# A change to a kernel

A Trainium2 kernel in Tile for eight cores. Each change is traced through the code before it is run; then its result is given, and at the end why.

## The reference

~~~python
import math
import jax, jax.numpy as jnp
from jax import lax
import numpy as np
D_MODEL = 2048
BATCH = 1
SEQ = 512
DEPTH = 2
D_FOURIER = D_MODEL // 4
FOURIER_GROUP = 128
N_FOURIER_GROUPS = D_FOURIER // FOURIER_GROUP
D_DIFF = D_MODEL // 2
DIFF_HEAD_DIM = 128
DIFF_HALF_DIM = DIFF_HEAD_DIM // 2
N_DIFF_HEADS = D_DIFF // DIFF_HEAD_DIM
D_GMLP = D_MODEL - D_FOURIER - D_DIFF
GMLP_GROUP = 128
N_GMLP_GROUPS = D_GMLP // GMLP_GROUP
CHUNK = 128
SPLIT_SIZES = (D_FOURIER, D_FOURIER, D_DIFF, D_DIFF, D_DIFF, D_DIFF, D_GMLP, D_GMLP, D_GMLP)
D_IN = sum(SPLIT_SIZES)
N_BUCKETS = 32
MAX_DISTANCE = 128
Q_BLOCK = 128
EPS = 1e-6
kernel_name = "hybrid_fourier_diffattn_sgu_encoder"
def rms_norm(x, g):
    xf = x.astype(jnp.float32)
    y = xf * lax.rsqrt(jnp.mean(xf * xf, axis=-1, keepdims=True) + EPS)
    return (y * g.astype(jnp.float32)).astype(x.dtype)
def t5_bucket(rel):
    nb = N_BUCKETS // 2
    ret = (rel > 0).astype(jnp.int32) * nb
    n = jnp.abs(rel)
    max_exact = nb // 2
    nf = jnp.maximum(n, 1).astype(jnp.float32)
    large = max_exact + (jnp.log(nf / max_exact) / math.log(MAX_DISTANCE / max_exact)
                         * (nb - max_exact)).astype(jnp.int32)
    large = jnp.minimum(large, nb - 1)
    return ret + jnp.where(n < max_exact, n, large)
def fourier_mix(xa, w_f):
    b, s, _ = xa.shape
    xg = xa.astype(jnp.float32).reshape(b, s, N_FOURIER_GROUPS, FOURIER_GROUP)
    f = jnp.fft.fft2(xg, axes=(1, 3), norm="ortho").real
    f = f.reshape(b, s, D_FOURIER).astype(xa.dtype)
    return f @ w_f
def diff_attention(q, k, v, rel_bias, lam, out_gain, lambda_init):
    b, s, _ = q.shape
    scale = DIFF_HALF_DIM ** -0.5
    q = q.reshape(b, s, N_DIFF_HEADS, 2, DIFF_HALF_DIM) * scale
    k = k.reshape(b, s, N_DIFF_HEADS, 2, DIFF_HALF_DIM)
    v = v.reshape(b, s, N_DIFF_HEADS, DIFF_HEAD_DIM)
    n_blocks = s // Q_BLOCK
    qb = q.reshape(b, n_blocks, Q_BLOCK, N_DIFF_HEADS, 2, DIFF_HALF_DIM).transpose(1, 0, 2, 3, 4, 5)
    starts = jnp.arange(n_blocks, dtype=jnp.int32) * Q_BLOCK
    k_pos = jnp.arange(s, dtype=jnp.int32)
    def block(args):
        q_blk, start = args
        logits = jnp.einsum('bqhcd,bkhcd->bhcqk', q_blk, k,
                            preferred_element_type=jnp.float32)
        q_pos = start + jnp.arange(Q_BLOCK, dtype=jnp.int32)
        bucket = t5_bucket(k_pos[None, :] - q_pos[:, None])
        bias = jnp.take(rel_bias, bucket, axis=0).astype(jnp.float32).transpose(2, 0, 1)
        p = jax.nn.softmax(logits + bias[None, :, None], axis=-1)
        w = p[:, :, 0] - lam * p[:, :, 1]
        return jnp.einsum('bhqk,bkhd->bqhd', w.astype(v.dtype), v)
    o = lax.map(block, (qb, starts))
    o = o.transpose(1, 0, 2, 3, 4).reshape(b, s, N_DIFF_HEADS, DIFF_HEAD_DIM)
    o = rms_norm(o, out_gain.reshape(N_DIFF_HEADS, DIFF_HEAD_DIM)) * (1.0 - lambda_init)
    return o.reshape(b, s, D_DIFF)
def spatial_gating(u, v, v_gain, w_s, b_s):
    b, s, _ = u.shape
    vg = rms_norm(v.reshape(b, s, N_GMLP_GROUPS, GMLP_GROUP),
                  v_gain.reshape(N_GMLP_GROUPS, GMLP_GROUP))
    vg = vg.reshape(b, s // CHUNK, CHUNK, N_GMLP_GROUPS, GMLP_GROUP)
    mixed = jnp.einsum('gpq,bnqgc->bnpgc', w_s, vg) + b_s.T[None, None, :, :, None]
    return u * mixed.reshape(b, s, D_GMLP)
def setup_float32(seed: int = 0) -> dict:
    key = jax.random.key(0)
    ks = jax.random.split(key, 13)
    nrm = jax.random.normal
    x = nrm(ks[0], (BATCH, SEQ, D_MODEL), jnp.float32)
    w_in = nrm(ks[1], (DEPTH, D_MODEL, D_IN), jnp.float32) * D_MODEL ** -0.5
    pre_gain = 1.0 + 0.02 * nrm(ks[2], (DEPTH, D_MODEL), jnp.float32)
    post_gain = 1.0 + 0.02 * nrm(ks[3], (DEPTH, D_MODEL), jnp.float32)
    w_fourier = nrm(ks[4], (DEPTH, D_FOURIER, D_FOURIER), jnp.float32) * D_FOURIER ** -0.5
    lambda_qk = 0.1 * nrm(ks[5], (DEPTH, 4, DIFF_HALF_DIM), jnp.float32)
    diff_out_gain = 1.0 + 0.02 * nrm(ks[6], (DEPTH, D_DIFF), jnp.float32)
    sg_v_gain = 1.0 + 0.02 * nrm(ks[7], (DEPTH, D_GMLP), jnp.float32)
    w_spatial = nrm(ks[8], (DEPTH, N_GMLP_GROUPS, CHUNK, CHUNK), jnp.float32) * CHUNK ** -0.5
    b_spatial = 1.0 + 0.02 * nrm(ks[9], (DEPTH, N_GMLP_GROUPS, CHUNK), jnp.float32)
    w_out = nrm(ks[10], (DEPTH, D_MODEL, D_MODEL), jnp.float32) * D_MODEL ** -0.5
    rel_bias = 0.5 * nrm(ks[11], (N_BUCKETS, N_DIFF_HEADS), jnp.float32)
    return {"x": x, "w_in": w_in, "pre_gain": pre_gain, "post_gain": post_gain,
            "w_fourier": w_fourier, "lambda_qk": lambda_qk, "diff_out_gain": diff_out_gain,
            "sg_v_gain": sg_v_gain, "w_spatial": w_spatial, "b_spatial": b_spatial,
            "w_out": w_out, "rel_bias": rel_bias}
def reference_float32(x, w_in, pre_gain, post_gain, w_fourier, lambda_qk, diff_out_gain,
              sg_v_gain, w_spatial, b_spatial, w_out, rel_bias):
    split_points = [int(o) for o in np.cumsum(SPLIT_SIZES)[:-1]]
    for l in range(DEPTH):
        lambda_init = 0.8 - 0.6 * math.exp(-0.3 * l)
        h = rms_norm(x, pre_gain[l])
        proj = h @ w_in[l]
        a_in, a_gate, q, k, v, b_gate, u, v_sg, c_gate = jnp.split(proj, split_points, axis=-1)
        y_a = fourier_mix(a_in, w_fourier[l])
        lq = lambda_qk[l].astype(jnp.float32)
        lam = jnp.exp(jnp.sum(lq[0] * lq[1])) - jnp.exp(jnp.sum(lq[2] * lq[3])) + lambda_init
        y_b = diff_attention(q, k, v, rel_bias, lam, diff_out_gain[l], lambda_init)
        y_c = spatial_gating(u, v_sg, sg_v_gain[l], w_spatial[l], b_spatial[l])
        y = jnp.concatenate([y_a * jax.nn.silu(a_gate),
                             y_b * jax.nn.silu(b_gate),
                             y_c * jax.nn.silu(c_gate)], axis=-1) @ w_out[l]
        x = x + rms_norm(y, post_gain[l])
    return x
_drawn_inputs = setup_float32
def setup_float32(seed=0):
    import zlib
    import numpy as np
    out = dict(_drawn_inputs(seed))
    spreads = {}
    factors = {}
    for name, (base, spread) in spreads.items():
        noise = np.random.default_rng([zlib.crc32(name.encode()), seed]).standard_normal(out[name].shape)
        drawn = base * np.exp(spread * noise) if base else spread * noise
        out[name] = __import__('jax').numpy.asarray(drawn.astype(out[name].dtype))
    for name, factor in factors.items():
        out[name] = (out[name] * factor).astype(out[name].dtype)
    return out
def setup_inputs():
    return {k: jnp.asarray(v).astype(jnp.bfloat16) for k, v in setup_float32(0).items()}
def reference(**inputs):
    out = reference_float32(**{k: v.astype(jnp.float32) for k, v in inputs.items()})
    return jax.tree.map(lambda v: v.astype(jnp.bfloat16), out)
~~~

## The kernel

This version passes the check below. Parts that the changes do not touch are left out, as marked.

~~~python
import math
import numpy as np
import ml_dtypes
import concourse.bass as bass
from concourse import mybir
BF = mybir.dt.bfloat16
F32 = mybir.dt.float32
ACT = mybir.ActivationFunctionType
ALU = mybir.AluOpType
AX = mybir.AxisListType
GROUPS = [list(range(8))]
EPS = 1e-6
def input_shard_spec():
    return {}
def _consts():
# ... lines 16 to 20 left out
    rel = np.arange(1024) - 511
# ... lines 22 to 26 left out
    kc = np.concatenate([np.eye(128), cs[0], cs[1]], 1).astype(bf)
    oh = onehot[:32].astype(bf)
# ... lines 29 to 34 left out
    dft = np.stack([c, sn]).transpose(2, 0, 1, 3).reshape(128, 4096).astype(bf)
    return kc, oh, dft, selb.reshape(24, 384)
def kernel(tc, ins, outs):
    nc = tc.nc
    kc_np, oh_np, dft_np, selb_np = _consts()
    kc_d = nc.inline_tensor(kc_np, name="kconst")
# ... lines 41 to 44 left out
    gpid = nc.gpsimd.partition_id()
    x = ins["x"]
    w_in, w_out = ins["w_in"], ins["w_out"]
    with (
        tc.sbuf_pool(name="const", bufs=1) as cp,
        tc.sbuf_pool(name="work", bufs=2) as wp,
        tc.psum_pool(name="ps", bufs=1) as pp,
        tc.tile_pool(name="dram", bufs=1, space=bass.MemoryType.DRAM) as dp,
    ):
# ... lines 54 to 69 stand in the diff
        for l in range(2):
            share = {"vu1": "wq0", "g21": "wtk0", "bg1": "wk0"}
            W.append({n: ct([128, 16, 256 if n == "tk" else 128], BF, f"w{n}{l}", tag=share.get(f"{n}{l}"))
# ... lines 73 to 80 stand in the diff
        hold = []
        def pace(d, n):
            if len(paced) >= n:
                behind(d, paced[-n])
            while hold:
                behind(d, hold.pop())
            paced.append(d)
# ... lines 88 to 93 left out
        def load_w(l, names):
            w = W[l]
            for n in names:
                if n in ("q", "k", "bg"):
                    load_cols(w[n], l, pid * 128 + {"q": 1024, "k": 2048, "bg": 4096}[n], 128)
                elif n == "tk":
                    v = w_in[l].rearrange("(t p) c -> p t c", p=128)
                    for h in range(2):
                        k = slice(h * 8, h * 8 + 8)
                        pace(nc.sync.dma_start(out=w[n][:, k, 0:128], in_=v[:, k, bass.ds(pid * 128 + 3072, 128)]), 4 - 2 * l)
                        pace(nc.sync.dma_start(out=w[n][:, k, 128:192], in_=v[:, k, bass.ds(pid * 64, 64)]), 4 - 2 * l)
                        pace(nc.sync.dma_start(out=w[n][:, k, 192:256], in_=v[:, k, bass.ds(pid * 64 + 5632, 64)]), 4 - 2 * l)
                elif n == "vu":
                    load_cols(w[n][:, :, 0:64], l, oth * 64 + 5632, 64)
                    load_cols(w[n][:, :, 64:128], l, pid * 64 + 5120, 64)
                else:
                    load_cols(w[n][:, :, 0:64], l, pid * 64 + 512, 64)
                    load_cols(w[n][:, :, 64:128], l, pid * 64 + 6144, 64)
        def load_wo(l):
            o = w_out[l]
            col = bass.ds(pid * 256, 256)
# ... lines 115 to 132 stand in the diff
        stg2 = ct([6, 128], BF, "stg2")
        oh = ct([32, 1024], BF, "oh", tag="fin")
        gq.dma_start(out=oh[:], in_=oh_d[:, :])
        gq.dma_start(out=stg2[0:2, :], in_=ins["pre_gain"][1].rearrange("(k p) -> k p", p=128)[bass.ds(gpid * 2, 2), :])
        gq.dma_start(out=stg2[2:4, :], in_=ins["post_gain"][0].rearrange("(k p) -> k p", p=128)[bass.ds(gpid * 2, 2), :])
        gq.dma_start(out=stg2[4:6, :], in_=ins["diff_out_gain"][:, bass.ds(gpid * 128, 128)])
        wf = ct([128, 2, 4, 64], BF, "wf")
        ws = ct([128, 2, 128], BF, "ws")
        bsr = ct([1, 2, 128], BF, "bsr")
        vgain = ct([128, 2, 64], BF, "vgain")
        pg1 = ct([128, 256], BF, "pg1")
        selb = ct([24, 3, 128], F32, "selb")
        gq.dma_start(out=selb[:], in_=selb_d[:, :].rearrange("p (n c) -> p n c", n=3))
        def small_loads(l):
            gq.dma_start(out=wf[:, l], in_=ins["w_fourier"][l].rearrange("(g p) c -> p g c", p=128)[:, :, bass.ds(gpid * 64, 64)])
            gq.dma_start(out=ws[:, l, :], in_=ins["w_spatial"][l, bass.ds(gpid // 2, 1), :, :].rearrange("a p q -> p (a q)"))
            gq.dma_start(out=bsr[:, l, :], in_=ins["b_spatial"][l, bass.ds(gpid // 2, 1), :])
            gq.dma_start(out=vgain[:, l, :], in_=ins["sg_v_gain"][l, bass.ds(gpid * 64, 64)].partition_broadcast(128))
        ones_bf = ct([128, 128], BF, "ones_bf")
        nc.vector.memset(ones_bf[:], 1.0)
        ones_f = ct([128, 128], F32, "ones_f")
# ... lines 154 to 161 left out
        identf = ct([128, 128], F32, "identf")
        nc.vector.tensor_copy(identf[:], ident)
        pvp = pmm((128, 16), BF)
        nc.tensor.transpose(pvp[:], stg[:], ident[0:16, 0:16])
        pv = ct([128, 22], F32, "pv")
        nc.vector.tensor_copy(pv[:, 0:16], pvp[:])
        def rsq(out, in_, scale):
            nc.scalar.activation(out, in_, ACT.Ln, scale=scale, bias=epst[0:in_.shape[0], :])
            nc.scalar.activation(out, out, ACT.Exp, scale=-0.5)
        rtok = [ct([128, 4], F32, f"rtok{l}") for l in range(2)]
        rbc = [ct([128, 512], F32, f"rbc{l}") for l in range(2)]
        xT = [ct([128, 16, 256], BF, f"xT{s}") for s in range(2)]
        hg = [ct([128, 8, 2, 256], BF, f"hg{s}", tag=f"xT{s}") for s in range(2)]
# ... lines 175 to 219 stand in the diff
            inc = cc.remote_dma_broadcast_einops(dst, src, remote_sem=cc.sems[i], repeat=pat)
            cc.wait_inc(cc.sems[i], inc, acquire=[dst])
        ov = outs[0][0].rearrange("(t p) (r f) -> p t r f", p=128, r=8)
        qT, kT, v, a, vs, vg, vu, gt, uvg, sown, yg, tk = ({} for _ in range(12))
# ... lines 224 to 234 left out
        def feat(n, l, s, mid=None):
            ps = pmm((128, 256))
            for k in range(16):
                if mid and k in mid:
                    mid[k]()
                nc.tensor.matmul(ps[:], W[l][n][:, k, :], hT(l, k, s), start=(k == 0), stop=(k == 15))
            return ps
        def sl(s):
            return slice(s * 256, (s + 1) * 256)
        def p_k(l, s, mid=None):
            ps = feat("k", l, s, mid)
# ... lines 246 to 249 left out
        def p_tok(l, s):
            for t in (2 * s, 2 * s + 1):
                ps = pmm((128, 256))
                o = (t % 2) * 128
                for k in range(16):
                    nc.tensor.matmul(ps[:], hT(l, k, s)[:, o:o + 128], W[l]["tk"][:, k, :], start=(k == 0), stop=(k == 15))
                rt = rtok[l][:, t:t + 1]
                nc.vector.tensor_scalar(tk[l][:, t, :], ps[:], rt, None, op0=ALU.mult)
# ... lines 258 to 262 left out
        X = {}
        def op(name, eng, dur, deps, fn, alloc=(), free=(), lat=None, dma=0.0, boost=0.0):
            assert name not in ops, name
            ops[name] = dict(name=name, eng=eng, dur=dur, deps=list(deps), fn=fn, alloc=list(alloc), free=list(free),
                             lat=0.2 if lat is None else lat, dma=dma, boost=boost)
            return name
        def schedule():
            prio = {}
            users = {n: [] for n in ops}
            for n, o in ops.items():
                for d in o["deps"]:
                    users[d].append(n)
            for n in reversed(list(ops)):
# ... lines 276 to 282 stand in the diff
            out = []
            while left:
                best = {}
                for n, o in left.items():
                    if any(d not in fin for d in o["deps"]):
# ... lines 288 to 294 left out
                    for tag, keys in want.items():
                        for x in range(len(keys)):
                            at = len(live[tag]) + x - SLOTS[tag]
# ... lines 298 to 327 left out
        def psn(key, tag="mm", shape=(128, 256), dt=F32):
            X[key] = pmm(shape, dt, tag)
            return X[key]
        NM = 0.1315
        def feat_ops(n, l, s, deps):
            key = f"{n}{l}{s}"
            for h in range(2):
                def fn(h=h):
                    if h == 0:
# ... lines 337 to 351 stand in the diff
                key = f"tok{l}{t}"
                for h in range(2):
                    def fn(h=h, key=key, o=(t % 2) * 128):
                        if h == 0:
# ... lines 356 to 369 stand in the diff
                nc.scalar.activation(X["sqo" + L][:], vu[l][0:64, sl(s)], ACT.Square)
            op("sqo" + L, "ACT", .31, ["vuev" + L], sqo_)
            def jv_():
                for t in (2 * s, 2 * s + 1):
                    jv = wp.tile([128, 64], BF, name="jv")
                    nc.vector.scalar_tensor_tensor(jv[:], vs[l][:, t, :], 1.0, vs[l][:, t, :], op0=ALU.mult, op1=ALU.mult, accum_out=sown[l][:, t:t + 1])
# ... lines 376 to 388 left out
        def gate_ops(l, s, h):
            L = f"{l}{s}{h}"
            n = ("g2", "bg")[h]
            g = gt[l][:, s, h, :]
            key = feat_ops(n, l, s, [f"hg{s}", f"ssp{s}"] if l else [])
            def ev():
# ... lines 395 to 401 stand in the diff
                nc.scalar.activation(xc[:], xc[:], ACT.Exp, scale=-1.0)
                nc.scalar.activation(xc[:], xc[:], ACT.Ln, bias=1.0)
                nc.scalar.activation(X["sg" + L][:], xc[:], ACT.Exp, scale=-1.0)
            op("gex" + L, "ACT", 1.2, ["gev" + L], ex, alloc=[("sg", "sg" + L)], free=["xc" + L])
            def g2_():
                nc.vector.tensor_tensor(g, g, X["sg" + L][:], op=ALU.mult)
# ... lines 408 to 410 left out
        def attn_ops(l, i):
            s, u = i // 2, i % 2
            L = f"{l}{i}"
            qs = slice(i * 128, (i + 1) * 128)
            def qk_():
                for c in range(2):
# ... lines 417 to 423 stand in the diff
                    if c == 0:
# ... lines 425 to 431 stand in the diff
                    (nl, nm), (p, sm) = X["nl" + L], X["p" + L]
                    nc.scalar.activation(p[:, c, :], nl[:, c, :], ACT.Exp, bias=nm[:, c:c + 1], scale=-1.0, accum_out=sm[:, c:c + 1])
                op(f"ex{L}{c}", "ACT", .71, [f"ttr{L}{c}"] + ([f"ex{L}0"] if c else []), ex, alloc=[] if c else [("p", "p" + L)], free=["nl" + L] if c else [])
            def dg_():
                sm = X["p" + L][1]
                nc.vector.reciprocal(sm[:], sm[:])
# ... lines 438 to 444 stand in the diff
                for kb in range(4):
                    for c in range(2):
                        nc.tensor.matmul(w[:, kb, :], p[:, c, kb * 128:(kb + 1) * 128], dg[:, c, :], start=(c == 0), stop=(c == 1))
            op("wt" + L, "PE", .53, ["dg" + L], wt_, alloc=[("lg", "wt" + L)], free=["p" + L, "dg" + L])
            def wts_():
                X["wts" + L] = wp.tile([128, 4, 128], BF, name="wts")
                nc.scalar.copy(X["wts" + L][:], X["wt" + L][:])
            op("wts" + L, "ACT", .48, ["wt" + L], wts_, alloc=[("wts", "wts" + L)], free=["wt" + L])
            def pv_():
                if u == 0:
# ... lines 455 to 461 stand in the diff
            def yac_():
                p = psn("yac" + L)
                for r in range(8):
                    nc.tensor.matmul(p[0:64, :], pq[l][:, r, :], uvg[l][:, r, sl(s)], start=(r == 0), stop=(r == 7))
                for u in range(2):
# ... lines 467 to 473 stand in the diff
            op("yacv" + L, "DVE", .34, ["yacp" + L, f"gg{L}0"], yacv, free=["yac" + L])
            pvs = [f"pv{l}{2 * s + u}" for u in range(2)]
            def sqb_():
                X["sqb" + L] = wp.tile([128, 256], BF, name="sqb")
                nc.scalar.activation(X["sqb" + L][:], X["o" + L][:], ACT.Square)
            op("sqb" + L, "ACT", .27, pvs, sqb_, free=["o" + L])
            def so_():
                nc.tensor.matmul(psn("bso" + L)[:], ones_bf[:], X["sqb" + L][:], start=True, stop=True)
            op("bso" + L, "PE", .14, ["sqb" + L], so_, alloc=[("mm", "bso" + L)])
# ... lines 483 to 489 stand in the diff
            op("ro" + L, "ACT", .82, ["bso" + L], ro_, free=["bso" + L])
            def yb_():
                X["ybt" + L] = wp.tile([128, 256], BF, name="yb")
                INS["yb", l, s] = nc.vector.tensor_tensor(X["ybt" + L][:], X["og" + L][:], X["ro" + L][:], op=ALU.mult)
            op("ybv" + L, "DVE", .34, ["og" + L, "ro" + L], yb_)
        def out_ops(l, s):
            L = f"{l}{s}"
            tag = "lg" if (l, s) == (1, 1) else "z"
            for h in range(2):
                for j in range(2):
                    def fn(h=h, j=j):
                        js = slice(j * 128, (j + 1) * 128)
                        if h == 0:
                            psn(f"z{L}{j}", tag)
                        for r in range(8):
# ... lines 505 to 511 stand in the diff
            x1s = lambda j: x1[:, j, sl(s)]
            def alloc_():
                if ("sq", s) not in X:
                    X["sq", s] = wp.tile([128, 2, 2, 256], BF, name="sqz", tag="sqz", bufs=2)
                return X["sq", s]
            for j in range(2):
                op(f"zsq{s}{j}", "ACT", .27, [f"out{L}1{j}"], lambda j=j: nc.scalar.activation(alloc_()[:, 0, j, :], X[f"z{L}{j}"][:], ACT.Square))
                op(f"zx{s}{j}", "DVE", .34, [f"out{L}1{j}", "resid"], lambda j=j: nc.vector.tensor_tensor(alloc_()[:, 1, j, :], X[f"z{L}{j}"][:], x1s(j), op=ALU.mult))
            def b_():
# ... lines 521 to 527 stand in the diff
            op(f"s1{s}", "DVE", .33, [f"stp{s}"], s1_, free=[f"stp{s}"])
        def chain2_ops(s):
            L = f"0{s}"
            def c1():
                nc.tensor.matmul(psn(f"rzp{s}")[:], selb[:, 0, :], ST[s][:], start=True, stop=True)
            op(f"rzp{s}", "PE", .6, [f"st{s}"], c1, alloc=[("mm", f"rzp{s}")])
# ... lines 534 to 571 left out
            op(f"rtok{s}", "DVE", .07, [f"rtp{s}"], lambda: nc.vector.tensor_copy(rtok[1][:, 2 * s:2 * s + 2], X[f"rtp{s}"][:]), free=[f"rtp{s}"])
            for j in range(2):
                def tr(j=j):
                    p = psn(f"xt{s}{j}")
                    for u in range(2):
                        t = 2 * s + u
                        nc.tensor.transpose(p[:, u * 128:(u + 1) * 128], x1[:, j, t * 128:(t + 1) * 128], identf[:])
                op(f"xt{s}{j}", "PE", .27, [f"x1{s}"], tr, alloc=[("mm", f"xt{s}{j}")])
                op(f"x1t{s}{j}", "DVE", .34, [f"xt{s}{j}", "x1tfree"], lambda j=j: nc.vector.tensor_copy(
                    x1t[:, 2 * s:2 * s + 2, j * 128:(j + 1) * 128], X[f"xt{s}{j}"][:].rearrange("p (t f) -> p t f", t=2)), free=[f"xt{s}{j}"])
        SZ = [wp.tile([128, 2], F32, name=f"sz{s}", bufs=1) for s in range(2)]
        RZT = [wp.tile([128, 2], F32, name=f"rzt{s}", bufs=1) for s in range(2)]
        fin = [ct([128, 2, 256], BF, f"fin{s}") for s in range(2)]
# ... lines 585 to 590 left out
        def fin_ops(s, us, dep):
            n = us.stop - us.start
            r = RZT[s][:, us]
            key = f"{s}{us.start}"
# ... lines 595 to 605 left out
        def opened(name, outs_, stream, after):
            def fn():
# ... lines 608 to 612 left out
        def send(name, dep, opening, i, dst, src, dma, pat="R p f -> S p R f", wait=0.7):
            return op(name, "Pool", .05, [dep, opening], lambda: bc(CC["cc"], i, dst(), src(), pat), dma=dma, lat=wait)
        uv = {}
        def uv_ops(l, last):
            def d_():
                p = psn(f"uv{l}", shape=(128, 512))
# ... lines 619 to 625 stand in the diff
            op(f"uvc{l}", "DVE", .6, [f"dft{l}"], c_, free=[f"uv{l}"])
            o = opened(f"u{l}", lambda: [uvg[l][:]], "u", last)
            send(f"u{l}", f"uvc{l}", o, 0, lambda: uvg[l][:], lambda: uv[l][:], 2.91)
            return [closed(f"u{l}", [f"u{l}"])]
# ... lines 630 to 634 left out
        def ccoll_ops(s, last):
# ... lines 636 to 639 left out
            o = opened(f"c{s}", outs_, s, last)
            send(f"st{s}", f"s1{s}", o, 0, lambda: ST[s][:], lambda: X["s1", s][:], .07, pat="R p f -> S (R p) f", wait=.5)
            chain2_ops(s)
            send(f"hg{s}", f"xg{s}", o, 1, hgv, lambda: X["xg", s][:].rearrange("p j f -> p (j f)"), 2.91)
# ... lines 644 to 723 stand in the diff
                    if i == 0:
                        hold.append(INS[hold_])
                    load_wo(1) if n == "wo" else load_w(1, [n])
                    if i == len(l_) - 1:
# ... lines 728 to 731 left out
        for s in range(2):
            q_ops(0, s)
            vu_ops(0, s)
            gate_ops(0, s, 0)
            gate_ops(0, s, 1)
# ... lines 737 to 748 stand in the diff
        chain_ops(0)
        last = ccoll_ops(0, last)
        loads(["s10"], ("s1", 0), ["vu"])
        loads(["xg0"], ("xg", 0), ["g2"])
# ... lines 753 to 801 left out
~~~

## The check

Each version is built for the chip and then run in the instruction-level simulator with its race detector on. The run must end, and the outputs must be finite and agree with the reference within bounds. A version can fail by a data race, a semaphore race, a deadlock, NaN or inf, wrong values, a read of memory that it has not written, or a refusal by the build. The simulator fills memory that was never written with NaN and refuses most reads of bytes that still belong to an earlier tile. Tile gives a tile its slot at its first write; tiles of one tag take their slots in the order in which the code first writes them, while other ready work may be reordered; a deadlock over slots is found when the kernel is built.

## Change 1, to the kernel above

~~~diff
--- before.py
+++ after.py
@@ -54,16 +54,16 @@
         def ct(shape, dt, name, tag=None, bufs=1):
             return cp.tile(shape, dt, name=name, tag=tag or name, bufs=bufs)
         def pmm(shape=(128, 512), dt=F32, tag="mm"):
-            return pp.tile(list(shape), dt, name="p" + tag, tag=tag, bufs={"mm": 3, "lg": 2, "z": 2}[tag])
+            return pp.tile(list(shape), dt, name="p" + tag, tag=tag, bufs={"mm": 3, "lg": 2, "z": 2, "o": 1}[tag])
         kc = ct([128, 384], BF, "kc")
         stg = ct([16, 128], BF, "stg")
+        nc.scalar.dma_start(out=kc[:], in_=kc_d[:, :])
         nc.scalar.dma_start(out=stg[:], in_=ins["pre_gain"][0].rearrange("(k p) -> k p", p=128))
-        nc.scalar.dma_start(out=kc[:], in_=kc_d[:, :])
         nc.scalar.preload_act_table_set("natural_log_exp_and_others")
         ident = kc[:, 0:128]
         xt = ct([128, 4, 2048], BF, "xt", tag="big")
         xv = x[0].rearrange("(t p) d -> p t d", p=128)
-        for t in range(2):
+        for t in range(4):
             nc.sync.dma_start(out=xt[:, t, :], in_=xv[:, t, :])
         pid = nc.sync.partition_id()
         W, Wo = [], []
@@ -73,8 +73,6 @@
                       for n in ("k", "tk", "q", "vu", "g2", "bg")})
             Wo.append(ct([128, 2, 8, 256], BF, f"wo{l}"))
         dft = ct([128, 2, 4, 512], BF, "dft")
-        def load_x(t):
-            pace(nc.sync.dma_start(out=xt[:, t, :], in_=xv[:, t, :]), 4)
         paced = []
         def behind(d, other):
             tc.add_manual_dep(d.ins, other.ins.name, mybir.DependencyInfo(mybir.DependencyClass.Sync, mybir.DependencyReason.DATA), reason="pace")
@@ -115,18 +113,15 @@
             pace(nc.sync.dma_start(out=Wo[l][0:64, 0, :, :], in_=o[0:512, :].rearrange("(r p) c -> p r c", p=64)[:, :, col]), 4 - 2 * l)
             pace(nc.sync.dma_start(out=Wo[l][64:128, 0, :, :], in_=o[1536:2048, :].rearrange("(r p) c -> p r c", p=64)[:, :, col]), 4 - 2 * l)
             pace(nc.sync.dma_start(out=Wo[l][:, 1, :, :], in_=o[512:1536, :].rearrange("(r p) c -> p r c", p=128)[:, :, col]), 4 - 2 * l)
-        load_w(0, ["k"])
-        load_x(2)
-        load_x(3)
         lqk = ct([128, 2, 4, 64], BF, "lqk")
         xown = ct([128, 4, 256], BF, "xown", tag="x1t")
-        load_w(0, ["tk", "q"])
-        nc.sync.dma_start(out=lqk[:], in_=ins["lambda_qk"][:, :, :].partition_broadcast(128))
+        load_w(0, ["k", "tk", "q"])
         nc.sync.dma_start(out=xown[:], in_=xv[:, :, bass.ds(pid * 256, 256)])
         for h in range(2):
             pace(nc.sync.dma_start(out=dft[:, h], in_=dft_d[:, h * 2048:h * 2048 + 2048].rearrange("p (t s) -> p t s", t=4)), 4)
         load_w(0, ["vu", "g2", "bg"])
         load_wo(0)
+        nc.scalar.dma_start(out=lqk[:], in_=ins["lambda_qk"][:, :, :].partition_broadcast(128))
         relb = ct([32, 1], BF, "relb")
         gq = nc.gpsimd
         gq.dma_start(out=relb[:], in_=ins["rel_bias"][:, bass.ds(gpid, 1)])
@@ -175,45 +170,30 @@
         def hT(l, k, s):
             return xT[s][:, k, :] if l == 0 else hg[s][:, k // 2, k % 2, :]
         ss0 = ct([128, 4], F32, "ss0")
-        def sumsq(t):
-            if t % 2 == 0:
-                sq = W[1]["k"]
-                nc.scalar.activation(sq[:].rearrange("p k c -> p (k c)"), xt[:, t, :], ACT.Square, accum_out=ss0[:, t:t + 1])
+        def sumsq(t, e):
+            sq = W[1]["k" if e is nc.scalar else "tk"][:].rearrange("p k c -> p (k c)")[:, 0:2048]
+            if e is nc.scalar:
+                e.activation(sq, xt[:, t, :], ACT.Square, accum_out=ss0[:, t:t + 1])
             else:
-                sq = W[1]["q"]
-                nc.vector.scalar_tensor_tensor(sq[:].rearrange("p k c -> p (k c)"), xt[:, t, :], 1.0, xt[:, t, :], op0=ALU.mult, op1=ALU.mult, accum_out=ss0[:, t:t + 1])
+                e.scalar_tensor_tensor(sq, xt[:, t, :], 1.0, xt[:, t, :], op0=ALU.mult, op1=ALU.mult, accum_out=ss0[:, t:t + 1])
         def prep_x(s):
+            xp = []
             for b in range(4):
                 ps = pmm((128, 4, 256), BF, tag="z" if b < 2 else "lg")
                 for u in range(2):
                     for d in range(4):
                         dd = b * 4 + d
                         nc.tensor.transpose(ps[:, d, u * 128:(u + 1) * 128], xt[:, 2 * s + u, dd * 128:(dd + 1) * 128], ident)
-                XP[s, b] = ps
-            sumsq(2 * s)
+                xp.append(ps)
             for b in range(4):
                 for d in range(4):
                     dd = b * 4 + d
                     if b % 2 == 0:
-                        nc.vector.tensor_scalar(xT[s][:, dd, :], XP[s, b][:, d, :], pv[:, dd:dd + 1], None, op0=ALU.mult)
+                        nc.vector.tensor_scalar(xT[s][:, dd, :], xp[b][:, d, :], pv[:, dd:dd + 1], None, op0=ALU.mult)
                     else:
-                        nc.scalar.activation(xT[s][:, dd, :], XP[s, b][:, d, :], ACT.Copy, scale=pv[:, dd:dd + 1])
-            if s == 0:
-                nc.vector.tensor_copy(relbb[:], relb[:].to_broadcast([32, 128]))
-            sumsq(2 * s + 1)
-            ts = slice(2 * s, 2 * s + 2)
-            rsq(rtok[0][:, ts], ss0[:, ts], 1.0 / 2048)
-        XP = {}
+                        nc.scalar.activation(xT[s][:, dd, :], xp[b][:, d, :], ACT.Copy, scale=pv[:, dd:dd + 1])
         relbb = ct([32, 128], BF, "relbb")
         xss = ct([128, 512], F32, "xss")
-        def prep_r(s):
-            rp = pmm((128, 256))
-            for u in range(2):
-                dgx = wp.tile([128, 128], F32, name="dgx")
-                nc.vector.tensor_scalar(dgx[:], identf[:], ss0[:, 2 * s + u:2 * s + u + 1], None, op0=ALU.mult)
-                nc.tensor.matmul(rp[:, u * 128:(u + 1) * 128], ones_f[:], dgx[:], start=True, stop=True)
-            rsq(rbc[0][:, s * 256:(s + 1) * 256], rp[:], 1.0 / 2048)
-            nc.vector.tensor_copy(xss[:, s * 256:(s + 1) * 256], rp[:])
         def coll(stream, outs_):
             return tc.collective(replica_groups=GROUPS, shared_outs=outs_, sems=len(outs_), stream=stream)
         def bc(cc, i, dst, src, pat="R p f -> S p R f"):
@@ -276,7 +256,7 @@
                 o = ops[n]
                 tail_ = max((prio[u] for u in users[n]), default=0.0)
                 prio[n] = o["dur"] + o["lat"] + o["dma"] + o["boost"] + tail_
-            fin, start, efree, dma_free = {}, {}, {}, 0.0
+            fin, start, efree, dma_free = {}, {}, {"PE": 10.5, "DVE": 14.0, "ACT": 14.0, "Pool": 15.0}, 36.0
             live = {t: [] for t in SLOTS}
             freed = {}
             left = dict(ops)
@@ -337,15 +317,15 @@
                         psn(key)
                     for k in range(8 * h, 8 * h + 8):
                         nc.tensor.matmul(X[key][:], W[l][n][:, k, :], hT(l, k, s), start=(k == 0), stop=(k == 15))
-                op(f"{key}.{h}", "PE", 8 * NM, deps + ([f"ld{n}"] if l and n != "k" else []) if h == 0 else [f"{key}.0"], fn, alloc=[("mm", key)] if h == 0 else [])
+                op(f"{key}.{h}", "PE", 8 * NM, deps + ([f"ld{n}"] if l and n != "k" else [] if l else [f"ld0{n}"]) if h == 0 else [f"{key}.0"], fn, alloc=[("mm", key)] if h == 0 else [])
             return key
         def q_ops(l, s):
             key = feat_ops("q", l, s, [f"hg{s}", f"ssp{s}"] if l else [])
-            op(f"qev{l}{s}", "DVE", .34, [key + ".1"] + ([f"rbc{s}"] if l else []), lambda: nc.vector.scalar_tensor_tensor(
+            op(f"qev{l}{s}", "DVE", .34, [key + ".1"] + [f"rbc{s}" if l else f"rb0{s}"], lambda: nc.vector.scalar_tensor_tensor(
                 qT[l][:, sl(s)], X[key][:], 0.125, rbc[l][:, sl(s)], op0=ALU.mult, op1=ALU.mult), free=[key])
         def k_ops(l, s):
-            key = feat_ops("k", l, s, [f"hg{s}", f"ssp{s}"])
-            op(f"kev{l}{s}", "DVE", .34, [key + ".1", f"rbc{s}"], lambda: nc.vector.tensor_tensor(
+            key = feat_ops("k", l, s, [f"hg{s}", f"ssp{s}"] if l else [])
+            op(f"kev{l}{s}", "DVE", .34, [key + ".1", f"rbc{s}" if l else f"rb0{s}"], lambda: nc.vector.tensor_tensor(
                 kT[l][:, sl(s)], X[key][:], rbc[l][:, sl(s)], op=ALU.mult), free=[key])
         def tok_ops(l, s):
             for t in (2 * s, 2 * s + 1):
@@ -356,14 +336,14 @@
                             psn(key)
                         for k in range(8 * h, 8 * h + 8):
                             nc.tensor.matmul(X[key][:], hT(l, k, s)[:, o:o + 128], W[l]["tk"][:, k, :], start=(k == 0), stop=(k == 15))
-                    op(f"{key}.{h}", "PE", 8 * NM, [f"hg{s}", f"rtp{s}", "ldtk"] if h == 0 else [f"{key}.0"], fn, alloc=[("mm", key)] if h == 0 else [])
-                op(f"tkev{l}{t}", "DVE", .4, [key + ".1", f"rtok{s}"], lambda t=t, key=key: nc.vector.tensor_scalar(
+                    op(f"{key}.{h}", "PE", 8 * NM, ([f"hg{s}", f"rtp{s}", "ldtk"] if l else ["ld0tk"]) if h == 0 else [f"{key}.0"], fn, alloc=[("mm", key)] if h == 0 else [])
+                op(f"tkev{l}{t}", "DVE", .4, [key + ".1", f"rtok{s}" if l else f"rt0{s}"], lambda t=t, key=key: nc.vector.tensor_scalar(
                     tk[l][:, t, :], X[key][:], rtok[l][:, t:t + 1], None, op0=ALU.mult), free=[key])
         def vu_ops(l, s):
             L = f"{l}{s}"
-            tkd = [f"tkev{l}{t}" for t in (2 * s, 2 * s + 1)] if l else []
+            tkd = [f"tkev{l}{t}" for t in (2 * s, 2 * s + 1)]
             key = feat_ops("vu", l, s, [f"hg{s}", f"ssp{s}"] if l else [])
-            op("vuev" + L, "DVE", .34, [key + ".1"] + ([f"rbc{s}"] if l else []), lambda: nc.vector.tensor_tensor(
+            op("vuev" + L, "DVE", .34, [key + ".1"] + [f"rbc{s}" if l else f"rb0{s}"], lambda: nc.vector.tensor_tensor(
                 vu[l][:, sl(s)], X[key][:], rbc[l][:, sl(s)], op=ALU.mult), free=[key])
             def sqo_():
                 X["sqo" + L] = wp.tile([64, 256], BF, name="sqo")
@@ -395,7 +375,7 @@
                 nc.vector.tensor_tensor(g, X[key][:], rbc[l][:, sl(s)], op=ALU.mult)
                 X["xc" + L] = wp.tile([128, 256], F32, name="xc", tag="f5", bufs=3)
                 nc.vector.tensor_scalar(X["xc" + L][:], g, -40.0, None, op0=ALU.max)
-            op("gev" + L, "DVE", .67, [key + ".1"] + ([f"rbc{s}"] if l else []), ev, free=[key], alloc=[("xc", "xc" + L)])
+            op("gev" + L, "DVE", .67, [key + ".1"] + [f"rbc{s}" if l else f"rb0{s}"], ev, free=[key], alloc=[("xc", "xc" + L)])
             def ex():
                 xc = X["xc" + L]
                 X["sg" + L] = wp.tile([128, 256], BF, name="sg", bufs=3)
@@ -417,7 +397,7 @@
                     cs = slice(64 * c, 64 * c + 64)
                     lg = psn(f"lg{L}{c}", "lg", (128, 512))
                     nc.tensor.matmul(lg[:], qT[l][cs, qs], kT[l][cs, :], start=True, stop=True)
-            kd = [f"kev{l}{t}" for t in range(2)] if l else []
+            kd = [f"kev{l}{t}" for t in range(2)]
             op("qk" + L, "PE", .37, [f"qev{l}{s}"] + kd, qk_, alloc=[("lg", f"lg{L}0"), ("lg", f"lg{L}1")])
             for c in range(2):
                 def ttr(c=c):
@@ -425,7 +405,7 @@
                         X["nl" + L] = wp.tile([128, 2, 512], F32, name="nl"), wp.tile([128, 2], F32, name="nm")
                     nl, nm = X["nl" + L]
                     nc.vector.tensor_tensor_reduce(nl[:, c, :], X[f"lg{L}{c}"][:], tb[:, 384 - 128 * i:896 - 128 * i], -1.0, 3e38, ALU.add, ALU.min, nm[:, c:c + 1])
-                op(f"ttr{L}{c}", "DVE", .61, ["qk" + L] + ([f"ttr{L}0"] if c else []), ttr, free=[f"lg{L}{c}"], alloc=[] if c else [("nl", "nl" + L)])
+                op(f"ttr{L}{c}", "DVE", .61, ["qk" + L, "tbl"] + ([f"ttr{L}0"] if c else []), ttr, free=[f"lg{L}{c}"], alloc=[] if c else [("nl", "nl" + L)])
                 def ex(c=c):
                     if c == 0:
                         X["p" + L] = wp.tile([128, 2, 512], BF, name="p"), wp.tile([128, 2], F32, name="sm")
@@ -438,7 +418,7 @@
                 dg = X["dg" + L] = wp.tile([128, 2, 128], BF, name="dg")
                 nc.vector.tensor_scalar(dg[:, 0, :], ident, sm[:, 0:1], None, op0=ALU.mult)
                 nc.vector.tensor_scalar(dg[:, 1, :], ident, sm[:, 1:2], neglam[:, l:l + 1], op0=ALU.mult, op1=ALU.mult)
-            op("dg" + L, "DVE", .6, [f"ex{L}1"], dg_, alloc=[("dg", "dg" + L)])
+            op("dg" + L, "DVE", .6, [f"ex{L}1", "lam"], dg_, alloc=[("dg", "dg" + L)])
             def wt_():
                 p, dg = X["p" + L][0], X["dg" + L]
                 w = psn("wt" + L, "lg", (128, 4, 128))
@@ -455,7 +435,7 @@
                     X[f"o{l}{s}"] = pp.tile([128, 256], F32, name="po", tag="o", bufs=1)
                 for kb in range(4):
                     nc.tensor.matmul(X[f"o{l}{s}"][:, u * 128:(u + 1) * 128], v[l][:, kb, :], X["wts" + L][:, kb, :], start=(kb == 0), stop=(kb == 3))
-            op("pv" + L, "PE", .27, ["wts" + L] + ([f"tkev{l}{t}" for t in range(4)] if l else []) + ([f"pv{l}{i - 1}"] if u else []), pv_,
+            op("pv" + L, "PE", .27, ["wts" + L] + [f"tkev{l}{t}" for t in range(4)] + ([f"pv{l}{i - 1}"] if u else []), pv_,
                alloc=[] if u else [("o", f"o{l}{s}")], free=["wts" + L])
         def y_ops(l, s):
             L = f"{l}{s}"
@@ -467,7 +447,7 @@
                     ts = slice(u * 128, (u + 1) * 128)
                     nc.tensor.matmul(p[64:128, ts], vg[l][:, 2 * s + u, :], wsT[l][:], start=True, stop=False)
                     nc.tensor.matmul(p[64:128, ts], ones_bf[0:1, 0:64], bsr[:, l, :], start=False, stop=True)
-            op("yacp" + L, "PE", 1.75, ["vg" + L, f"gev{L}0", f"u{l}"] + (["small1"] if l else []), yac_, alloc=[("mm", "yac" + L)])
+            op("yacp" + L, "PE", 1.75, ["vg" + L, f"gev{L}0", f"u{l}", f"small{l}"], yac_, alloc=[("mm", "yac" + L)])
             def yacv():
                 X["yact" + L] = wp.tile([128, 256], BF, name="yac")
                 INS["yac", l, s] = nc.vector.tensor_tensor(X["yact" + L][:], X["yac" + L][:], gt[l][:, s, 0, :], op=ALU.mult)
@@ -483,7 +463,7 @@
             def og_():
                 X["og" + L] = wp.tile([128, 256], F32, name="og")
                 nc.vector.scalar_tensor_tensor(X["og" + L][:], X["o" + L][:], gl[:, l:l + 1], gt[l][:, s, 1, :], op0=ALU.mult, op1=ALU.mult)
-            op("og" + L, "DVE", .4, pvs + [f"gg{L}1"], og_, free=["o" + L])
+            op("og" + L, "DVE", .4, pvs + [f"gg{L}1", "lam"], og_, free=["o" + L])
             def ro_():
                 X["ro" + L] = wp.tile([128, 256], F32, name="ro")
                 rsq(X["ro" + L][:], X["bso" + L][:], 1.0 / 128)
@@ -505,7 +485,7 @@
                             y, w = yg[l][s][h][:, r, :], Wo[l][:, h, r, :]
                             nc.tensor.matmul(X[f"z{L}{j}"][:], w[:, js] if l == 0 else y[:, js], y if l == 0 else w,
                                              start=(h == 0 and r == 0), stop=(h == 1 and r == 7))
-                    op(f"out{L}{h}{j}", "PE", 8 * NM, [("yac", "yb")[h] + L] + (["ldwo"] if l else []) + ([f"out{L}0{j}"] if h else []), fn,
+                    op(f"out{L}{h}{j}", "PE", 8 * NM, [("yac", "yb")[h] + L] + ["ldwo" if l else "ld0wo"] + ([f"out{L}0{j}"] if h else []), fn,
                        alloc=[] if h else [(tag, f"z{L}{j}")])
         def chain_ops(s):
             L = f"0{s}"
@@ -521,7 +501,7 @@
                 p = psn(f"stp{s}", shape=(3, 256))
                 for n in range(4):
                     nc.tensor.matmul(p[:], sel[:, n % 2, n // 2, :], X["sq", s][:, n // 2, n % 2, :], start=(n == 0), stop=(n == 3))
-            op(f"stp{s}", "PE", .54, [f"zsq{s}0", f"zsq{s}1", f"zx{s}0", f"zx{s}1"], b_, alloc=[("mm", f"stp{s}")])
+            op(f"stp{s}", "PE", .54, [f"zsq{s}0", f"zsq{s}1", f"zx{s}0", f"zx{s}1", "pv2"], b_, alloc=[("mm", f"stp{s}")])
             def s1_():
                 X["s1", s] = wp.tile([3, 256], F32, name="s1")
                 INS["s1", s] = nc.vector.tensor_copy(X["s1", s][:], X[f"stp{s}"][:])
@@ -619,7 +599,7 @@
                 for h in range(2):
                     for t in range(4):
                         nc.tensor.matmul(p[64 * h:64 * h + 64, :], a[l][:, t, :], dft[:, h, t, :], start=(t == 0), stop=(t == 3))
-            op(f"dft{l}", "PE", 1.8 if l == 0 else 1.2, [f"tkev{l}{t}" for t in range(4)] if l else [], d_, alloc=[("mm", f"uv{l}")])
+            op(f"dft{l}", "PE", 1.8 if l == 0 else 1.2, [f"tkev{l}{t}" for t in range(4)] + ([] if l else ["ld0dft"]), d_, alloc=[("mm", f"uv{l}")])
             def c_():
                 uv[l] = ct([128, 512], BF, f"uv{l}", tag="uv")
                 nc.vector.tensor_copy(uv[l][:], X[f"uv{l}"][:])
@@ -644,80 +624,127 @@
             return [closed(f"c{s}", [f"st{s}", f"hg{s}"])]
         ST, INS = {}, {}
         prep = []
+        SQE = nc.vector
+        ARRIVE = dict(k=11.5, tk=16.0, q=19.0, xown=20.0, dft=23.3, vu=26.3, g2=29.3, bg=32.3, wo=36.0, ws=17.0, lqk=17.0)
+        SSQ = [10.0, 14.0]
         done = order("PE", "DVE", "Activation", "Pool")
+        sumsq(0, nc.scalar)
+        prep_x(0)
+        nc.vector.tensor_copy(relbb[:], relb[:].to_broadcast([32, 128]))
+        sumsq(1, SQE)
+        prep_x(1)
+        sumsq(2, nc.scalar)
+        sumsq(3, SQE)
+        load_w(1, ["k"])
         small_loads(0)
-        prep_x(0)
-        k0 = feat("k", 0, 0)
+        for n, t in ARRIVE.items():
+            op("ld0" + n, "in " + n, t, [], lambda: None, lat=0.0)
         drow = ct([128, 1024], BF, "drow", tag="rz")
-        ps = [pmm() for h in range(2)]
-        for h in range(2):
-            nc.tensor.matmul(ps[h][:], relbb[:], oh[:, h * 512:(h + 1) * 512], start=True, stop=True)
-        nc.vector.tensor_copy(drow[:, 0:512], ps[0][:])
-        nc.scalar.copy(drow[:, 512:1024], ps[1][:])
-        prep_r(0)
-        nc.vector.tensor_tensor(kT[0][:, sl(0)], k0[:], rbc[0][:, sl(0)], op=ALU.mult)
-        prep_x(1)
         dscr = dp.tile([128, 1024], BF, name="dscr")
-        nc.scalar.dma_start(out=dscr[:], in_=drow[:])
         tb = ct([128, 896], BF, "tb")
-        dap = dscr[:]
-        gq.dma_start(out=tb[:], in_=bass.AP(dap.tensor, dap.offset + 127, [[1023, 128], [1, 896]]))
-        small_loads(1)
-        gq.dma_start(out=pg1[:], in_=ins["post_gain"][1, bass.ds(gpid * 256, 256)].partition_broadcast(128))
-        k1 = feat("k", 0, 1)
-        prep_r(1)
-        nc.vector.tensor_tensor(kT[0][:, sl(1)], k1[:], rbc[0][:, sl(1)], op=ALU.mult)
-        p_tok(0, 0)
-        load_w(1, ["k"])
-        pvp = pmm((128, 6), BF)
-        nc.tensor.transpose(pvp[:], stg2[:], ident[0:6, 0:6])
-        nc.vector.tensor_copy(pv[:, 16:22], pvp[:])
+        def rel_():
+            for h in range(2):
+                nc.tensor.matmul(psn(f"rel{h}", shape=(128, 512))[:], relbb[:], oh[:, h * 512:(h + 1) * 512], start=True, stop=True)
+        def tb_():
+            dap = dscr[:]
+            gq.dma_start(out=tb[:], in_=bass.AP(dap.tensor, dap.offset + 127, [[1023, 128], [1, 896]]))
+            small_loads(1)
+            gq.dma_start(out=pg1[:], in_=ins["post_gain"][1, bass.ds(gpid * 256, 256)].partition_broadcast(128))
+        op("rel", "PE", .5, [], rel_, alloc=[("mm", "rel0"), ("mm", "rel1")])
+        op("drow0", "DVE", .6, ["rel"], lambda: nc.vector.tensor_copy(drow[:, 0:512], X["rel0"][:]), free=["rel0"])
+        def drow_():
+            nc.scalar.copy(drow[:, 512:1024], X["rel1"][:])
+            nc.scalar.dma_start(out=dscr[:], in_=drow[:])
+        op("drow1", "ACT", .55, ["rel", "drow0"], drow_, free=["rel1"])
+        op("tbl", "Pool", 5.0, ["drow1"], tb_, lat=4.0)
+        def norm_ops(s):
+            ts = slice(2 * s, 2 * s + 2)
+            op(f"ss{s}", "in ss", SSQ[s], [], lambda: None, lat=0.0)
+            op(f"rt0{s}", "ACT", .43, [f"ss{s}"], lambda: rsq(rtok[0][:, ts], ss0[:, ts], 1.0 / 2048))
+            dg2 = []
+            def dgx_():
+                for u in range(2):
+                    dg2.append(wp.tile([128, 128], F32, name="dgx", tag="dgx", bufs=2))
+                    nc.vector.tensor_scalar(dg2[u][:], identf[:], ss0[:, 2 * s + u:2 * s + u + 1], None, op0=ALU.mult)
+            op(f"dgx{s}", "DVE", .4, [f"ss{s}"], dgx_)
+            def rp_():
+                p = psn(f"rp{s}", "o")
+                for u in range(2):
+                    nc.tensor.matmul(p[:, u * 128:(u + 1) * 128], ones_f[:], dg2[u][:], start=True, stop=True)
+            op(f"rp{s}", "PE", .52, [f"dgx{s}"], rp_, alloc=[("o", f"rp{s}")])
+            op(f"rb0{s}", "ACT", .82, [f"rp{s}"], lambda: rsq(rbc[0][:, sl(s)], X[f"rp{s}"][:], 1.0 / 2048), free=[f"rp{s}"])
+            op(f"xss{s}", "DVE", .33, [f"rp{s}"], lambda: nc.vector.tensor_copy(xss[:, sl(s)], X[f"rp{s}"][:]), free=[f"rp{s}"])
         sel = ct([128, 2, 2, 3], BF, "sel")
-        nc.vector.memset(sel[:], 0.0)
-        nc.vector.memset(sel[:, :, 0, 0:1], 1.0)
-        for j in range(2):
-            g = pv[:, 18 + j:19 + j]
-            nc.vector.tensor_copy(sel[:, j, 1, 1:2], g)
-            nc.vector.tensor_tensor(sel[:, j, 0, 2:3], g, g, op=ALU.mult)
-        wsT, pq = [], []
-        def small(l):
-            ps = pmm((128, 128), BF)
-            nc.tensor.transpose(ps[:], ws[:, l, :], ident)
-            t_ = ct([128, 128], BF, f"wsT{l}")
-            nc.vector.tensor_copy(t_[:], ps[:])
-            wsT.append(t_)
-            pqt = ct([128, 8, 64], BF, f"pq{l}")
-            ps = pmm((128, 8, 64))
-            for r in range(8):
-                nc.tensor.matmul(ps[:, r, :], kc[:, 128 + 128 * (r % 2):256 + 128 * (r % 2)], wf[:, l, r // 2, :], start=True, stop=True)
-            nc.scalar.activation(pqt[:], ps[:], ACT.Copy, scale=1.0 / 256)
-            pq.append(pqt)
-        small(0)
+        op("pv2p", "PE", .12, [], lambda: nc.tensor.transpose(psn("pv2", shape=(128, 6), dt=BF)[:], stg2[:], ident[0:6, 0:6]), alloc=[("mm", "pv2")])
+        def pv2_():
+            nc.vector.tensor_copy(pv[:, 16:22], X["pv2"][:])
+            nc.vector.memset(sel[:], 0.0)
+            nc.vector.memset(sel[:, :, 0, 0:1], 1.0)
+            for j in range(2):
+                g = pv[:, 18 + j:19 + j]
+                nc.vector.tensor_copy(sel[:, j, 1, 1:2], g)
+                nc.vector.tensor_tensor(sel[:, j, 0, 2:3], g, g, op=ALU.mult)
+        op("pv2", "DVE", .5, ["pv2p"], pv2_, free=["pv2"])
+        wsT, pq = {}, {}
+        def small_ops(l):
+            def a_():
+                nc.tensor.transpose(psn(f"sma{l}", shape=(128, 128), dt=BF)[:], ws[:, l, :], ident)
+            op(f"sma{l}", "PE", .12, ["ld0ws"], a_, alloc=[("mm", f"sma{l}")])
+            def at():
+                wsT[l] = ct([128, 128], BF, f"wsT{l}")
+                nc.vector.tensor_copy(wsT[l][:], X[f"sma{l}"][:])
+            op(f"wsT{l}", "DVE", .13, [f"sma{l}"], at, free=[f"sma{l}"])
+            def b_():
+                p = psn(f"smb{l}", shape=(128, 8, 64))
+                for r in range(8):
+                    nc.tensor.matmul(p[:, r, :], kc[:, 128 + 128 * (r % 2):256 + 128 * (r % 2)], wf[:, l, r // 2, :], start=True, stop=True)
+            op(f"smb{l}", "PE", .28, ["ld0ws"], b_, alloc=[("mm", f"smb{l}")])
+            def bt():
+                pq[l] = ct([128, 8, 64], BF, f"pq{l}")
+                nc.scalar.activation(pq[l][:], X[f"smb{l}"][:], ACT.Copy, scale=1.0 / 256)
+            op(f"small{l}", "ACT", .48, [f"smb{l}", f"wsT{l}"], bt, free=[f"smb{l}"])
         x1 = ct([128, 2, 512], F32, "x1")
         xg0 = ct([128, 2, 512], BF, "xg0")
         x1t = ct([128, 4, 256], F32, "x1t", tag="x1t")
-        for j in range(2):
-            ps = pmm((128, 512), BF)
-            for t in range(4):
-                nc.tensor.transpose(ps[:, t * 128:(t + 1) * 128], xown[:, t, j * 128:(j + 1) * 128], ident)
-            nc.vector.tensor_copy(x1[:, j, :], ps[:])
-            nc.vector.tensor_scalar(xg0[:, j, :], ps[:], pv[:, 16 + j:17 + j], None, op0=ALU.mult)
+        def resid_ops():
+            for j in range(2):
+                def tr(j=j):
+                    p = psn(f"xo{j}", shape=(128, 512), dt=BF)
+                    for t in range(4):
+                        nc.tensor.transpose(p[:, t * 128:(t + 1) * 128], xown[:, t, j * 128:(j + 1) * 128], ident)
+                op(f"xo{j}", "PE", .3, ["ld0xown"], tr, alloc=[("mm", f"xo{j}")])
+                op(f"x1c{j}", "DVE", .6, [f"xo{j}"], lambda j=j: nc.vector.tensor_copy(x1[:, j, :], X[f"xo{j}"][:]))
+                op(f"xgc{j}", "DVE", .4, [f"x1c{j}", "pv2"], lambda j=j: nc.vector.tensor_scalar(xg0[:, j, :], X[f"xo{j}"][:], pv[:, 16 + j:17 + j], None, op0=ALU.mult), free=[f"xo{j}"])
+            op("resid", "DVE", 0.0, ["xgc0", "xgc1", "lam"], lambda: None, lat=0.0)
+            op("x1tfree", "DVE", 0.0, ["resid"], lambda: None, lat=0.0)
         lprod = ct([128, 2, 2, 64], F32, "lprod")
-        nc.vector.tensor_tensor(lprod[:], lqk[:, :, 0:4:2, :], lqk[:, :, 1:4:2, :], op=ALU.mult)
         lsum = ct([128, 2, 2], F32, "lsum")
-        nc.vector.reduce_sum(lsum[:], lprod[:], axis=AX.X)
         lexp = ct([128, 2, 2], F32, "lexp")
-        nc.scalar.activation(lexp[:], lsum[:], ACT.Exp)
         neglam = ct([128, 2], F32, "neglam")
-        nc.vector.tensor_tensor(neglam[:], lexp[:, :, 1], lexp[:, :, 0], op=ALU.subtract)
         gl = ct([128, 2], F32, "gl")
-        for l in range(2):
-            li = 0.8 - 0.6 * math.exp(-0.3 * l)
-            nc.vector.tensor_scalar(neglam[:, l:l + 1], neglam[:, l:l + 1], -li, None, op0=ALU.add)
-            nc.vector.tensor_scalar(gl[:, l:l + 1], pv[:, 20 + l:21 + l], 1.0 - li, None, op0=ALU.mult)
         pgg = ct([128, 2], F32, "pgg")
-        nc.vector.tensor_tensor(pgg[:], pv[:, 16:18], pv[:, 18:20], op=ALU.mult)
-        p_tok(0, 1)
+        def lam_ops():
+            def a_():
+                nc.vector.tensor_tensor(lprod[:], lqk[:, :, 0:4:2, :], lqk[:, :, 1:4:2, :], op=ALU.mult)
+                nc.vector.reduce_sum(lsum[:], lprod[:], axis=AX.X)
+            op("lsum", "DVE", .8, ["ld0lqk"], a_)
+            op("lexp", "ACT", .1, ["lsum"], lambda: nc.scalar.activation(lexp[:], lsum[:], ACT.Exp))
+            def b_():
+                nc.vector.tensor_tensor(neglam[:], lexp[:, :, 1], lexp[:, :, 0], op=ALU.subtract)
+                for l in range(2):
+                    li = 0.8 - 0.6 * math.exp(-0.3 * l)
+                    nc.vector.tensor_scalar(neglam[:, l:l + 1], neglam[:, l:l + 1], -li, None, op0=ALU.add)
+                    nc.vector.tensor_scalar(gl[:, l:l + 1], pv[:, 20 + l:21 + l], 1.0 - li, None, op0=ALU.mult)
+                nc.vector.tensor_tensor(pgg[:], pv[:, 16:18], pv[:, 18:20], op=ALU.mult)
+            op("lam", "DVE", .6, ["lexp", "pv2"], b_)
+        for s in range(2):
+            norm_ops(s)
+            k_ops(0, s)
+        for s in range(2):
+            tok_ops(0, s)
+        small_ops(0)
+        lam_ops()
+        resid_ops()
         def loads(deps, hold_, l_):
             for i, n in enumerate(l_):
                 def fn(i=i, n=n):
@@ -737,12 +764,7 @@
             attn_ops(0, 2 * s)
             attn_ops(0, 2 * s + 1)
             y_ops(0, s)
-        op("resid", "DVE", 0.0, [], lambda: None)
-        op("x1tfree", "DVE", 0.0, ["resid"], lambda: None)
-        def sm1():
-            small(1)
-        op("small1", "PE", .4, [], sm1, alloc=[("mm", "sma"), ("mm", "smb")])
-        op("small1f", "DVE", .2, ["small1"], lambda: None, free=["sma", "smb"])
+        small_ops(1)
         last = ycoll_ops(0, 0, last)
         loads(["ybv00"], ("yb", 0, 0), ["tk", "q"])
         out_ops(0, 0)
~~~

### Trace

1. Hunks in order.
 - `pmm` gains tag `"o"` with one buffer; `kc` is loaded before `stg`; four x loads replace two.
 - `load_x` goes; `load_w(0, ["k","tk","q"])` is one call; `lqk` moves to the scalar queue.
 - `sumsq(t, e)` uses `W[1]["k"]` or `W[1]["tk"]` as scratch; `prep_r` and the rsq inside `prep_x` go.
 - `schedule` starts from nonzero `efree` and `dma_free`.
 - The q, k, tok, vu, gate, qk, ttr, dg, pv, yacp, og, out, stp and dft ops get layer-0 dependencies.
 - The prologue becomes ops: `rel`, `drow*`, `tbl`, `norm_ops`, `pv2`, `small_ops`, `resid_ops`, `lam_ops`, plus dummy `ld0*` arrivals.
 - Old `resid`, `x1tfree`, `small1`, `small1f` go; `small_ops(1)` takes their place.

2. PSUM total. Tags give mm 3, lg 2, z 2, o 1: eight banks. `pv_` already used `tag="o", bufs=1`, with the name `"po"`, which `pmm` also forms. `rp` is 256 fp32 = 1 KiB, inside a bank. The `prep_x` tiles are 4*256 bf16 = 2 KiB, exactly one bank. Space closes.

3. x and constants. `xt[:, t, :]` is written for t = 0..3 before `prep_x` and `sumsq` are traced. `ident` comes from `kc`, and `stg` still precedes its transpose. `lqk` is written by the scalar DMA before `lsum` is traced. Removing `load_x` leaves no caller. DMA orders change, but these DMAs write different bytes and Tile derives waits from the tiles, so their order among themselves carries no correctness.

4. Scratch of `sumsq`. Calls are (0, scalar), (1, vector), (2, scalar), (3, vector). `k` flattens to 16*128 = 2048 columns; `tk` to 16*256 = 4096, cut to 2048. Both match `xt[:, t, :]`. `load_w(1, ["k"])` is traced after `sumsq(2, ...)`, so it overwrites a finished scratch; `tk` of layer 1 is loaded much later. `W[1]["k"]` and `W[1]["tk"]` are not among the shared tags `vu1, g21, bg1`. `ss0` columns 0..3 are all written before `norm_ops` functions run.

5. `prep_x`. For s = 0, PE fills z, z, lg, lg; DVE evacuates b = 0, 2 and ACT b = 1, 3. For s = 1 the first transposes wait for those evacuations. ACT order is sumsq 0, evacuation 0, evacuation 1, sumsq 2; DVE is evacuation 0, `relbb`, sumsq 1, evacuation 1, sumsq 3. No evacuation waits on a later PE tile. Closed.

6. Does the insertion order serve `schedule`? It walks `reversed(list(ops))` and reads `prio[u]` of users, so every dependency must be inserted first. `rel`, `drow0`, `drow1`, `tbl` are in order. `norm_ops(s)` precedes `k_ops(0, s)`, so `rb0{s}` exists before `kev0{s}`; `tok_ops` follow. `pv2` precedes `lam`, and `lam_ops()` precedes `resid_ops()`. `small0` precedes `yacp0*`; `small_ops(1)` is inserted before layer 1. `ld0*` are first. Names such as `pv2`, `ss0`, `rt00`, `rb00`, `xo0` do not meet printed ones like `pv00`, `ssp0`, `rbc0`.

7. The dummy engines. `"in " + n` is a separate modelled engine per arrival, while both `ss` ops share `"in ss"`: the first ends at 10 or 14, the second at 24. That only delays modelled readiness. The earlier `efree` was `{}`, so some default for an unseen engine exists in the left-out lines.

8. Slot "o". `rp0` takes it, and `rb00` and `xss0` both free it, as `sqb` and `og` both free `o`. `rp1` takes it too, in either order. `pv00` needs `kev01` through `qk`, hence `rb01`, hence `rp1`, so `rp1` cannot be stuck behind `o00`. The layer-1 readers of `xss` stand in left-out lines and show no dependency on `xss{s}`. But `o00` can be allocated only after `xss1` frees the bank, and the layer-0 result chain follows `pv`. Closed by `free=[f"rp{s}"]`.
 The two `start=True` matmuls of `rp` write columns 0..127 and 128..255. By the Trainium skill's PSUM page the second clears bits over the bank, not data, and neither accumulates. Closed.

9. `dgx` has two buffers that the model does not count. Can `dgx1` on DVE stand before `rp0` and block it? The shared `"in ss"` engine separates readiness by at least 10 units, while `dgx` is .4 and `rp` needs only bank "o", free at that time. `rp` of the first half is therefore placed before the second `dgx`. The opposite selection of halves is symmetrical. No cycle.

10. mm slots. `rel` takes two at 10.5 and `pv2p` can take the third at about 11. `k00` then waits until `drow0`, modelled from 14.0. None of the evacuations `drow0`, `drow1` and `pv2` needs an mm slot. `xgc` needs `pv2`, whose `pv2p` has no dependency and is placed early, so `xo0` and `xo1` cannot fill the slots ahead of it. `kev` needs `rb0`, fed from bank "o". No cycle among holders.

11. Who writes `ws[:, 1, :]` before `sma1`? `small_loads(1)` now runs inside `tb_`, but `sma1` and `smb1` depend only on `ld0ws`. Tile orders by trace order, so a placement of `sma1` before `tbl` would read unwritten bytes. By the numbers: `rel` ends at 11.0; `drow0` starts near 14.0 to 14.9 on DVE; `drow1` follows near 15 to 16; `tbl` starts on Pool near 15.6 to 16.5. `ld0ws` ends at 17.0, so `sma1` starts at 17.0 at the earliest. It also competes with `tok` (ready at 16.0), `k` and `sma0`, which have longer tails, since `small1` serves only layer-1 `yacp`. `tbl` feeds every `ttr` and ranks high. The model places `tbl` first; the margin is real but not enforced. The exact selection rule is in left-out lines.

12. `pv[:, 16:22]`, `sel`, `gl`, `neglam`, `pgg`. `stp` names `pv2`; `dg` and `og` name `lam`; `xgc` names `pv2`; later chain work passes through `zx`, which names `resid`, which names `lam`. All writes precede their reads. `wsT` and `pq` became dicts; `small{l}` depends on `wsT{l}` and writes `pq[l]`, and `yacp` names `small{l}`. `lam` reads `lexp` after `lexp`, itself after `lsum`.

13. Tag reuse. `x1t` shares a slot with `xown`: its first write `x1t{s}{j}` names `x1tfree`, after both `xgc`, so the `xo` transposes are done. `hg{s}` shares with `xT{s}`: k, tok, q, vu and gate of half s all feed `yac`/`yb` of that half, before its result collective. `g21` over `wtk0` follows all `tkev` through `pv00`; `bg1` over `wk0` follows both `kev`. `vu1` over `wq0` depends on `s10`; `q01` is not an ancestor, but its operands arrive at 19.0, long before any modelled send (`dma_free` 36.0). `drow` is released after its DMA, which `tbl` follows.

14. `tb` still goes through `dscr`: `drow_` traces the write, `tb_` the diagonal read, and `tbl` names `drow1`; `ttr` now names `tbl`. Operands: `drow1` on ACT and `drow0` on DVE read PSUM, while Pool issues only DMAs. All legal.

15. Weighing. Every moved read has an earlier traced writer. The riskiest is `sma1`/`smb1` on `ws[:, 1]` and `wf[:, 1]`, held only by `ws=17.0` against `tbl` near 16. If that slipped, the failure at `smb1` would be an unwritten read. The forecast is that the version passes.

Verdict before the run: it passes the check (chance of passing: 77 in 100).

### Result

The version passed the check.

## Why change 1 passed

A near version gave wrong values:

~~~text
AssertionError: relative error 4.063514e-01 > 2e-2
assert 0.40635135112394594 < 0.02
~~~

From that version to this one:

~~~diff
--- before.py
+++ after.py
@@ -122,5 +122,4 @@
         load_w(0, ["vu", "g2", "bg"])
         load_wo(0)
-        load_w(1, ["k"])
         nc.scalar.dma_start(out=lqk[:], in_=ins["lambda_qk"][:, :, :].partition_broadcast(128))
         relb = ct([32, 1], BF, "relb")
@@ -637,4 +636,5 @@
         sumsq(2, nc.scalar)
         sumsq(3, SQE)
+        load_w(1, ["k"])
         small_loads(0)
         for n, t in ARRIVE.items():
~~~

The easiest place to break is the scratch of `sumsq`. For the scalar calls it is `W[1]["k"]`: `e.activation(sq, xt[:, t, :], ACT.Square, accum_out=ss0[:, t:t + 1])` writes squares over all 2048 columns, which is the whole weight tile. Tile orders accesses to one tile by the order in which the code makes them, so the last writer in the code must be the weight load.

In the passing version `load_w(1, ["k"])` stands after `sumsq(2, nc.scalar)` and `sumsq(3, SQE)`. The load waits for the squares, and layer 1 multiplies by real weights.

The near version had the load after `load_wo(0)`, before both scalar calls. The squares of x rows then replaced the loaded weights, and `feat_ops("k", l, s, ...)` for layer 1 read them as `W[l][n]`. Every access was ordered and every byte written, so no race or unwritten read was reported. Only the comparison could object: `relative error 4.063514e-01 > 2e-2`. Moving that one line is the whole difference between the versions.

The vector scratch, `W[1]["tk"]`, is loaded only by `loads(["ybv00"], ("yb", 0, 0), ["tk", "q"])`, after the sums. The deciding rule, dependencies by code order, comes from the Tile language and is confirmed by this pair of runs.

On a chip. No chip run of this version is shown, and a pass in the simulator leaves that open.

The trace in hindsight. The forecast was right. Step 4 decided it: `load_w(1, ["k"])` is "traced after `sumsq(2, ...)`, so it overwrites a finished scratch", exactly what the near version reverses.

Step 15 ranked `ws[:, 1]` and `wf[:, 1]` as riskiest instead; the pass shows that in this build `sma1` and `smb1` did not read them unwritten, though no printed dependency enforces it.

Steps 7, 9, 10 and 11 rested on the left-out selection rule and default of `schedule`, and step 8 on unprinted readers of `xss`. The pass settles, for this build, that no slot deadlock arose. Step 13 placed `q01` before `s10` by modelled times, also without a printed dependency.

To carry over. When a weight tile doubles as scratch and its load moves, check that the load stands in the code after the last scratch write and before the first weight read; a load that stands before the scratch write is synchronised cleanly and shows only as wrong values.
